# A change to a kernel

A Trainium2 kernel in Tile. Each change is traced through the code before it is run; then its result is given, and at the end why.

## The inputs

From the reference program:

~~~python
D_MODEL = 1024
BATCH = 1
SEQ = 1024
DEPTH = 1
GRID_W = 64
D_MIX = D_MODEL
D_CONV = D_MIX // 2
D_ATTN = D_MIX - D_CONV
HEAD_DIM = 64
N_HEADS = D_ATTN // HEAD_DIM
CONV_WIDTH = 31
NA_ROWS = 8
NA_COLS = 16
D_FF = -(-8 * D_MODEL // (3 * 256)) * 256
D_IN = 2 * D_CONV + 3 * D_ATTN
EPS = 1e-6
kernel_name = "hybrid_conformer_conv_neighbourhood_attn_block"
_drawn_inputs = setup_inputs
def setup_inputs(seed: int = 0) -> dict:
    key = jax.random.key(seed)
    ks = jax.random.split(key, 16)
    f32 = jnp.float32
    n = lambda k, shape, s: (jax.random.normal(k, shape, f32) * s).astype(f32)
    return {
        "x": n(ks[0], (BATCH, SEQ, D_MODEL), 1.0),
        "norm1_g": 1.0 + n(ks[1], (DEPTH, D_MODEL), 0.02),
        "w_in": n(ks[2], (DEPTH, D_MODEL, D_IN), D_MODEL ** -0.5),
        "q_norm_g": 1.0 + n(ks[3], (DEPTH, HEAD_DIM), 0.02),
        "k_norm_g": 1.0 + n(ks[4], (DEPTH, HEAD_DIM), 0.02),
        "rpb": n(ks[5], (DEPTH, N_HEADS, 2 * NA_ROWS - 1, 2 * NA_COLS - 1), 0.1),
        "dw_kernel": n(ks[6], (DEPTH, CONV_WIDTH, D_CONV), CONV_WIDTH ** -0.5),
        "dw_bias": n(ks[7], (DEPTH, D_CONV), 0.02),
        "conv_ln_g": 1.0 + n(ks[8], (DEPTH, D_CONV), 0.02),
        "conv_ln_b": n(ks[9], (DEPTH, D_CONV), 0.02),
        "w_out": n(ks[10], (DEPTH, D_MIX, D_MODEL), D_MIX ** -0.5),
        "norm2_g": 1.0 + n(ks[11], (DEPTH, D_MODEL), 0.02),
        "w_gate": n(ks[12], (DEPTH, D_MODEL, D_FF), D_MODEL ** -0.5),
        "w_up": n(ks[13], (DEPTH, D_MODEL, D_FF), D_MODEL ** -0.5),
        "w_down": n(ks[14], (DEPTH, D_FF, D_MODEL), D_FF ** -0.5),
    }
def setup_inputs(seed=0):
    import zlib
    import numpy as np
    out = dict(_drawn_inputs(seed))
    spreads = {}
    factors = {'norm1_g': 5.151,
     'q_norm_g': 8.0,
     'k_norm_g': 8.0,
     'rpb': 5.783,
     'dw_bias': 11.391,
     'conv_ln_g': 19.796,
     'conv_ln_b': 19.197,
     'norm2_g': 4.093}
    for name, (base, spread) in spreads.items():
        noise = np.random.default_rng([zlib.crc32(name.encode()), seed]).standard_normal(out[name].shape)
        drawn = base * np.exp(spread * noise) if base else spread * noise
        out[name] = __import__('jax').numpy.asarray(drawn.astype(out[name].dtype))
    for name, factor in factors.items():
        out[name] = (out[name] * factor).astype(out[name].dtype)
    return out
~~~

## The kernel

This version passes the check below. Parts that the changes do not touch are left out, as marked.

~~~python
import numpy as np
import concourse.bass as bass
import concourse.tile as tile
from concourse import bacc, bass_utils, mybir
F32 = mybir.dt.float32
F32R = mybir.dt.float32r
AF = mybir.ActivationFunctionType
OP = mybir.AluOpType
PSUM = bass.MemoryType.PSUM
P = 128
D = 1024
S = 1024
KB = D // P
DC = 512
NH = 8
HD = 64
CW = 31
FF = 2816
FB = FF // P
EPS = 1e-6
NEG = -1e30
GW = 64
AR = 12
SIDE = (16, 17, 18, 19, 20, 21, 22)
WIN = ((0, 24, 8), (8, 32, 0), (24, 32, 0), (40, 24, 0))
def layout(v):
# ... lines 27 to 29 left out
    qkv = w_in[:, 2 * DC:].reshape(4, 2, P, 3, 512).transpose(3, 0, 2, 1, 4)
    gu = np.stack([f["w_gate"], f["w_up"]]).reshape(2, KB, P, FB, P).transpose(3, 0, 2, 1, 4)
    wd = f["w_down"].reshape(FB, P, D)
    par = np.concatenate([
        f["norm1_g"].reshape(KB, P).T,
# ... lines 35 to 37 left out
        f["conv_ln_b"].reshape(4, P).T,
        np.concatenate([f["q_norm_g"]] * 2)[:, None],
        np.concatenate([f["k_norm_g"]] * 2)[:, None],
        f["norm2_g"].reshape(KB, P).T,
    ], axis=1)
    xt = f["x"].T.reshape(4, 2, P, 2, 512).transpose(3, 0, 2, 1, 4)
    out = {
# ... lines 45 to 49 left out
        "qkv": qkv.reshape(3, 4, P, 1024),
        "wo": f["w_out"],
        "gu": gu.reshape(FB, 2, P, KB * P),
        "wd": wd,
        "rpb": f["rpb"],
# ... lines 55 to 57 left out
def body(tc, a):
    from contextlib import ExitStack
    with ExitStack() as ctx:
        build(ctx, tc, a)
def build(ctx, tc, a):
    nc = tc.nc
    pe, act, dve, pool = nc.tensor, nc.scalar, nc.vector, nc.gpsimd
    sb = ctx.enter_context(tc.tile_pool(name="sb", bufs=1))
    ps = ctx.enter_context(tc.tile_pool(name="ps", bufs=1, space=PSUM))
    ctx.enter_context(tc.manual_schedule())
    dr = ctx.enter_context(tc.tile_pool(name="dr", bufs=1, space=bass.MemoryType.DRAM))
    def T(tag, shape, bufs, name, dt=F32):
        return sb.tile(shape, dt, tag=tag, bufs=bufs, name=name)
    def G(name, dt=F32):
        return T("G", [P, 1024], 21, name, dt)
    def R(name):
        return T("R", [P, 1024], 3, name)
    def H(name, dt=F32):
        return T("H", [P, 4096], 7, name, dt)
    def ST(name, dt=F32):
        return T("st", [P, 512], 5, name, dt)
    def SM(name, n=8):
        return T("sm", [P, 8], 16, name)[:, :n]
    def mm(name):
        return ps.tile([P, 512], F32, tag="mm", bufs=4, name=name)
    def tp(name):
        return ps.tile([P, 512], F32, tag="tp", bufs=2, name=name)
    def cv(name):
        return ps.tile([P, 1024], F32, tag="cv", bufs=1, name=name)
    def split(hi, lo, src, sub=(pool,)):
        act.copy(hi, src)
        n = src.shape[-1] // len(sub)
        for i, eng in enumerate(sub):
            sl = slice(i * n, (i + 1) * n)
            eng.tensor_tensor(*[w[..., sl] for w in (lo, src, hi.bitcast(F32))], OP.subtract)
    def mac(acc, l, r, start, stop):
        (lh, ll), (rh, rl) = l, r
        pe.matmul(acc, lh, rh, start=start, stop=False, skip_group_check=True)
        pe.matmul(acc, lh, rl, start=False, stop=False, skip_group_check=True)
        pe.matmul(acc, ll, rh, start=False, stop=stop, skip_group_check=True)
    def lr(w):
        return w[:, :512], w[:, 512:]
    woven = []
    def weave():
        if woven:
            woven.pop(0)()
    def unravel():
        while woven:
            weave()
    chunks, raws = [], {}
    pos = [0, 0]
    def want(src, name, dst, sub=(pool,)):
        chunks.append((src, name, dst, sub))
    def issue():
        if pos[0] < len(chunks):
            src, name, _, _ = chunks[pos[0]]
            if pos[0] not in raws:
                raws[pos[0]] = R(name + "r")
            d = raws[pos[0]]
            if len(src.shape) == 3:
                d = d.rearrange("p (k m) -> p k m", k=src.shape[1])
            sl = slice(512 if name == "wk0" else 0, None)
            nc.sync.dma_start(d[:, sl], src[:, sl])
            pos[0] += 1
    def take(n=1, ahead=True):
        for _ in range(n):
            i = pos[1]
            while pos[0] <= i:
                issue()
            _, _, dst, sub = chunks[i]
            hi, lo = dst()
            split(hi, lo, raws.pop(i), sub)
            pos[1] += 1
            if ahead and pos[0] < i + 4:
                issue()
    def take_parts(jobs, n=4, sub=pool):
        i = pos[1]
        hi, lo = chunks[i][2]()
        w = 1024 // n
        def part(o):
            sl = slice(o, o + w)
            split(hi[:, sl], lo[:, sl], raws[i][:, sl], (sub,))
            if o + w == 1024:
                raws.pop(i)
                issue()
        pos[1] += 1
        jobs.extend(lambda o=o: part(o) for o in range(0, 1024, w))
    def g_pair(name, into):
        def dst():
            hl = (G(name + "h", F32R), G(name + "l", F32R))
            into.append(hl)
            return hl
        return dst
    def quad(name, into):
        held, n = [], [0]
        def dst():
            if not held:
                held.append(H(name, F32R))
            o = n[0] * 2048
            n[0] += 1
            hl = (held[0][:, o:o + 1024], held[0][:, o + 1024:o + 2048])
            into.append(hl)
            return hl
        return dst
# ... lines 162 to 164 left out
    for k2 in range(4):
        want(a["qkv"][1, k2], f"wk{k2}", wkq if k2 < 2 else g_pair(f"wk{k2}", wn[1]), (dve, pool))
    for c in range(4):
        for i in (1, 0):
            want(a["ag"][4 * i + c], f"ag{i}{c}", g_pair(f"ag{i}{c}", wag[i, c]))
    for n in (0, 2):
        for k2 in range(4):
            want(a["qkv"][n, k2], f"w{n}{k2}", w0q if n == 0 and k2 < 2 else g_pair(f"w{n}{k2}", wn[n]))
    wo, woq = {}, []
    def wo_dst(d, k0):
        def dst():
            if (d, k0 // 4) == (1, 1):
                if not woq:
                    woq.append(H(f"wo{d}{k0}", F32R))
                o = k0 % 4 * 1024
                hl = (woq[0][:, o:o + 1024], woq[0][:, o + 1024:o + 2048])
            else:
                hl = (G(f"wo{d}{k0}h", F32R), G(f"wo{d}{k0}l", F32R))
            for j in range(2):
                wo[d, k0 + j] = [w[:, j * 512:(j + 1) * 512] for w in hl]
            return hl
        return dst
    for d in range(2):
        for k0 in (4, 6, 0, 2):
            want(a["wo"][k0 * P:(k0 + 2) * P, d * 512:(d + 1) * 512].rearrange("(k p) m -> p k m", p=P),
                 f"wo{d}{k0}", wo_dst(d, k0), (pool,) * 4 if d == 0 and k0 < 4 else (pool,))
    hT = [[H(f"hT{h}{w}", F32R).rearrange("p (k s) -> p k s", s=512) for w in range(2)] for h in range(2)]
    x_t, xr = {}, {}
    FIRST, SECOND, ALL = slice(0, 256), slice(256, 512), slice(0, 512)
    def load_x(t):
        x_t[t] = G(f"x{t}")
        nc.sync.dma_start(x_t[t], a["x"][t * P:(t + 1) * P, :])
    def load_xt(h, kp, sl):
        if (h, kp) not in xr:
            xr[h, kp] = G(f"xt{h}{kp}").rearrange("p (k s) -> p k s", s=512)
        ks = slice(1, 2) if (h, kp, sl) == (0, 0, FIRST) else slice(0, 2)
        nc.sync.dma_start(xr[h, kp][:, ks, sl], a["xt"][h, kp][:, ks, sl])
    xr[0, 0] = G("xt00").rearrange("p (k s) -> p k s", s=512)
    raws[0] = R("wk0r")
    ones = ST("ones")[:, :P]
    ident = T("ident", [P, P], 1, "ident")
    par = T("par", [P, 154], 1, "par")
    one = T("one", [P, 1], 1, "one")
    xa = ST("xa")[:, :258]
    nc.sync.dma_start(xa, a["xa"])
    nc.scalar.dma_start(raws[0][:, :512], chunks[0][0][:, :512])
# ... lines 211 to 219 left out
    qg, kg, g2 = par[:, 144:145], par[:, 145:146], par[:, 146:154]
    eps = T("eps", [P, 1], 1, "eps")
    dve.memset(eps, EPS)
    dve.memset(one, 1.0)
    warm = SM("warm", 1)
    act.activation(warm, eps, AF.Sqrt)
    pool.memset(ones, 1.0)
    run_up = tp("up")
    for _ in range(9):
        pe.matmul(run_up[:, :P], ones, ones, start=True, stop=True)
    pool.affine_select(ident, ones, pattern=[[-1, P]], compare_op=OP.is_equal, fill=0.0,
                       base=0, channel_multiplier=1)
    qgs = T("qgs", [P, 1], 1, "qgs")
    t1 = [dr.tile([NH, 16, 15, ncol], F32, name=f"t1{ty}") for ty, ncol in enumerate((24, 32, 24))]
    tf = {(rh, ty): dr.tile([16, 8, NH, AR * t1[ty].shape[-1]], F32, name=f"tf{rh}{ty}")
          for rh in range(2) for ty in range(3)}
    def rstd_of(ss, scale, name):
        n = ss.shape[-1]
        sd = SM(name + "d", n)
        act.activation(sd, ss, AF.Sqrt, bias=eps, scale=scale)
        r = SM(name + "r", n)
        dve.reciprocal(r, sd)
        return r
    r1 = T("r1", [P, 8], 1, "r1")
    def h_split(h, k, sl):
        src, g = xr[h, k // 2][:, k % 2, sl], g1[:, k:k + 1]
        if (h, sl) == (0, FIRST) and k < 2:
            g = xa[:, 256 + k:257 + k]
            if k == 0:
                src = xa[:, :256]
        hi, lo = [w[:, k, sl] for w in hT[h]]
        act.activation(hi, src, AF.Copy, scale=g)
        dve.scalar_tensor_tensor(lo, src, g, hi.bitcast(F32), OP.mult, OP.subtract)
    def bn_sum(t, ss=None):
        st, mv = T("bn", [P, 2, 6], 2, f"sb{t}"), SM(f"sv{t}", 2)
        ss = SM(f"s1{t}", 1) if ss is None else ss
        for i in range(2):
            dve.bn_stats(st[:, i], x_t[t][:, i * 512:(i + 1) * 512])
        dve.bn_aggr(mv, st)
        dve.scalar_tensor_tensor(ss, mv[:, 0:1], mv[:, 0:1], mv[:, 1:2], OP.mult, OP.add)
        return ss, 1.0
    def sq_sum(t, ss=None):
        ss = SM(f"s1{t}", 1) if ss is None else ss
        act.activation(cv(f"j{t}"), x_t[t], AF.Square, accum_out=ss)
        return ss, 1.0 / D
    def stats1(t):
        root1(t, *(bn_sum if t % 2 else sq_sum)(t))
    def root1(t, ss, scale):
        n = ss.shape[-1]
        sd = SM(f"sd1{t}", n)
        act.activation(sd, ss, AF.Sqrt, bias=eps, scale=scale)
        dve.reciprocal(r1[:, t:t + n], sd)
    rb = []
    def r_rows(h):
        if not rb:
            rb.append(G("rb"))
        pt = tp(f"rb{h}")
        for i in range(4):
            pe.transpose(pt[:, i * P:(i + 1) * P], r1[:, 4 * h + i:4 * h + i + 1].to_broadcast([P, P]), ident)
        dve.tensor_copy(rb[0][:, h * 512:(h + 1) * 512], pt)
    def nat(n, t, bank=mm):
        z = bank(f"z{n}{t}")
        h, o = divmod(t * P, 512)
        for k in range(KB):
            mac(z, [q[:, k, o:o + P] for q in hT[h]],
                [q[:, (k % 2) * 512:(k % 2) * 512 + 512] for q in wn[n][k // 2]], k == 0, k == KB - 1)
            weave()
        return z
    u = []
    def span(t):
        lo, hi = max(0, 15 - t), min(S, S + 15 - t)
        return slice(lo, hi), slice(lo + t - 15, hi + t - 15)
# ... lines 292 to 329 left out
    def side():
        next(sides, None)
    conv = conv_taps()
    def pump(n):
        for _ in range(n):
            if not next(conv, False):
                return
# ... lines 337 to 350 left out
    def head_scale(n, t, z, sd):
        r = SM(f"r{n}{t}")
        dve.reciprocal(r, sd)
        zn = ST(f"zn{n}{t}")
        dve.scalar_tensor_tensor(zn.rearrange("p (h d) -> p h d", d=HD), z.rearrange("p (h d) -> p h d", d=HD),
                                 r1[:, t:t + 1], r[:, :, None].to_broadcast([P, NH, HD]), OP.mult, OP.mult)
        return zn
# ... lines 358 to 368 left out
    vd = dr.tile([S, 512], F32, name="vd")
    def value_out(t, z):
        vs = ST(f"vs{t}")
        act.activation(vs, z, AF.Copy, scale=r1[:, t:t + 1])
        nc.scalar.dma_start(vd[t * P:(t + 1) * P, :], vs)
    pend = []
    def step(post=None, n_taps=4):
        todo = pend[:]
        pend.clear()
# ... lines 378 to 385 left out
    def head_post(n, t, z, lag=7):
        def f(n_taps):
            sd = head_sq(n, t, z)
            pump(2 + {(1, 5): 3, (0, 1): 2}.get((n, t), 0))
            zn = head_scale(n, t, z, sd)
            pump(1)
            woven.extend([lambda: None] * lag)
            woven.append(lambda: head_T(n, t, zn))
        return f
    def glu_step(c, h, part, accs, extra=None):
        acc = accs[part] = mm(f"gl{c}{h}{part}")
        w = [q.rearrange("p (k m) -> p k m", m=P) for q in wag[1 - part, c][0]]
# ... lines 398 to 402 left out
        def gate(n_taps):
            sg = accs["sg"] = ST(f"sg{c}{h}")
            row = rb[0][:, h * 512:(h + 1) * 512]
            dve.tensor_tensor(sg, acc, row, OP.mult)
            act.activation(sg, sg, AF.Sigmoid)
            pump(2 if (c, h) == (1, 0) else 1)
            dve.tensor_tensor(sg, sg, row, OP.mult)
            pump(n_taps - 2)
        def val(n_taps):
            if h == 0:
                u.append([G(f"u{c}"), False])
            dve.tensor_tensor(u[c][0][:, h * 512:(h + 1) * 512], acc, accs["sg"], OP.mult)
            u[c][1] = h == 1
            pump(3)
# ... lines 417 to 421 left out
        def fill1(ty):
            n = 15 * t1[ty].shape[-1]
            nc.sync.dma_start(t1[ty].rearrange("h j u b -> (h j) (u b)"), neg[:, :n])
        def fill2(rh, ty):
            n = 3 * AR * t1[ty].shape[-1] if ty != 1 else 2 * AR * 32
            for o in range(0, NH * AR * t1[ty].shape[-1], n):
                w = min(n, NH * AR * t1[ty].shape[-1] - o)
                nc.sync.dma_start(tf[rh, ty].rearrange("j i h c -> (j i) (h c)")[:, o:o + w], neg[:, :w])
        def run(ty, j):
            b0, shift = ((max(j - 8, 0), 15), (j, 7), (min(j, 8), 7))[ty]
            o = b0 - j + shift
            nc.sync.dma_start(t1[ty][:, j, :, b0:b0 + 16], a["rpb"][:, :, o:o + 16])
        def rows_of(rh, ty, i):
            ncol = t1[ty].shape[-1]
            a0 = max(i - 4, 0) if rh == 0 else min(i, 4)
            u0 = a0 - i + (7 if rh == 0 else 3)
            nc.sync.dma_start(tf[rh, ty][:, i, :, a0 * ncol:(a0 + 8) * ncol],
                              t1[ty][:, :, u0:u0 + 8, :].rearrange("h j u b -> j h (u b)"))
# ... lines 440 to 448 left out
    def behind(n=6):
        for _ in range(n):
            if aside_dma:
                aside_dma.pop(0)()
    def project(n, t, post):
        z = nat(n, t)
        step(post(n, t, z))
    zs = [mm(f"z1{t}") for t in range(4)]
    def four(kp, js, ts):
        for j, t in ((j, t) for j in js for t in ts):
            k = 2 * kp + j
            mac(zs[t], [q[:, k, t * P:(t + 1) * P] for q in hT[0]],
                [q[:, j * 512:(j + 1) * 512] for q in wn[1][kp]], k == 0, k == KB - 1)
# ... lines 462 to 508 left out
        woven[at_] = lambda k=k: h_split(1, k, ALL)
# ... lines 510 to 565 left out
    at = []
# ... lines 567 to 589 left out
    def score_exp(i, hh):
        e = es[i][:, hh]
        act.activation(e, e, AF.Exp, bias=mx.pop((i, hh)), scale=-1.0, accum_out=sums[i][:, hh:hh + 1])
    def both(i, s):
        for hh in range(2):
            score_max(i, hh, s)
            score_exp(i, hh)
    def score_norm(i):
        rs = sums.pop(i)
        dve.reciprocal(rs, rs)
        for hh in range(2):
            pool.tensor_scalar(es[i][:, hh], es[i][:, hh], rs[:, hh:hh + 1], 1.0, op0=OP.mult, op1=OP.mult)
    def flip(i):
        s_, hp = divmod(i, 4)
        m = 4 * WIN[order[s_][1]][1]
        if i % 2 == 0:
            cvs[i] = cv(f"p{i}")
        pp[i] = lr(cvs[i]) if i % 2 == 0 else [mm(f"p{i}{hh}") for hh in range(2)]
        for hh, pt in enumerate(pp[i]):
            for g in range(3):
                pe.transpose(pt[:m, g * P:(g + 1) * P], es[i][:, hh, g * m:(g + 1) * m], ident)
    def flip_out(i, hh=None):
        m = 4 * WIN[order[i // 4][1]][1]
        w = et[i][:m, :, :384]
        pTs[i] = [w[:, h].rearrange("p (n q) -> p n q", q=P) for h in range(2)]
        if hh is None:
            dve.tensor_copy(w, cvs[i].rearrange("p (h n) -> p h n", h=2)[:m, :, :384])
        else:
            act.copy(w[:, hh], pp[i][hh][:m, :384])
# ... lines 619 to 628 left out
    def at_of(s_):
        rh, cb = order[s_]
        o = rh * 512 + cb * P
        return [w[:, :, o:o + P] for w in at]
    def evac_hi(s_):
        if not at:
            at.extend(H(f"at{w}", F32R).rearrange("p (k s) -> p k s", s=S) for w in range(2))
        act.copy(at_of(s_)[0], os_[s_])
    def evac_lo(s_):
        hi, lo = at_of(s_)
        dve.tensor_tensor(lo, os_[s_], hi.bitcast(F32), OP.subtract)
    def value(t):
        z = nat(2, t, mm if t < 6 else tp)
        step(lambda n_taps: (value_out(t, z), pump(n_taps)))
    jobs = []
    def load_window(cb):
        load_vw(cb, 0, 1)
        load_vw(cb, 2, 3)
# ... lines 647 to 668 left out
    def second():
        both(2, score_mm(2))
        score_norm(2)
# ... lines 672 to 678 left out
    xd = dr.tile([KB, P, S], F32, name="xd")
    cm, xT, acc = [], {}, {}
    OUTER, INNER = "outer", "inner"
    def cols(w, sel):
        if sel == OUTER:
            return w.rearrange("p (b q) -> p b q", b=4)[:, 0:4:3]
        return w[:, P:3 * P] if sel == INNER else w
    def proj(m, h, ks, sel=None, every=1):
        out = cols(acc[m, h], sel)
        for n, k in enumerate(ks):
            r = [cols((w[:, k] if k < 4 else w[:, k - 4])[:, h * 512:(h + 1) * 512], sel) for w in (cm if k < 4 else at)]
            mac(out, [w[:, m % 4 * P:m % 4 * P + P] for w in wo[m // 4, k]], r, k == 4 and sel != INNER, k == 3)
            if n % every == every - 1:
                weave()
    def conv_T(t):
        y = cv(f"y{t}")[:, :512] if t in (0, 3) else tp(f"y{t}")
        for c in range(4):
            pe.transpose(y[:, c * P:(c + 1) * P], u[c][0][:, t * P:(t + 1) * P], ident)
        return y
# ... lines 698 to 721 left out
    def conv_silu(h, c):
        y = tp(f"z{h}{c}")
        for i in range(4):
            pe.transpose(y[:, i * P:(i + 1) * P], xh[4 * h + i][:, c * P:(c + 1) * P], ident)
        act.activation(y, y, AF.Silu, bias=lnb[:, c:c + 1], scale=lng[:, c:c + 1])
        hi, lo = [w[:, c, h * 512:(h + 1) * 512].rearrange("p (b j i) -> p b j i", b=4, j=16) for w in cm]
        split(hi, lo, y.rearrange("p (i b j) -> p b j i", b=4, j=16), (dve,))
    xh = []
    def load_xT(m):
        xT[m] = G(f"xT{m}")
        nc.sync.dma_start(xT[m], a["xp"][m])
    def resid(m, h):
        w = xT[m][:, h * 512:(h + 1) * 512]
        dve.tensor_tensor(w, acc[m, h], w, OP.add)
        nc.sync.dma_start(xd[m][:, h * 512:(h + 1) * 512], w)
    def fill(m, *ks):
        if not acc:
            act.activation(warm, eps, AF.Sqrt)
        if (m, 0) not in acc:
            acc[m, 0] = mm(f"pj{m}0")
        proj(m, 0, ks, OUTER)
# ... lines 743 to 795 left out
    conv_stats(0, conv_T(0))
    woven.extend([lambda: (weigh(31), evac_hi(7), evac_lo(7)), lambda: conv_stats(1, conv_T(1)), lambda: None])
    for t in range(2, 8):
        woven.extend([lambda t=t: conv_stats(t, conv_T(t)), lambda: None])
    ATTN, CONV = (4, 5, 6, 7), (0, 1, 2, 3)
    take()
    for m in range(2):
        proj(m, 0, ATTN, INNER, 2)
    take()
    for m in range(2, 4):
        acc[m, 0] = mm(f"pj{m}0")
        proj(m, 0, ATTN)
    cc = cv("pj01")
    acc[0, 1], acc[1, 1] = cc[:, :512], cc[:, 512:]
    proj(0, 1, ATTN)
    act.activation(warm, eps, AF.Silu)
    conv_silu(0, 0)
    proj(1, 1, ATTN)
    for m in range(6):
        load_xT(m)
    later = [(0, c) for c in range(1, 4)] + [(1, c) for c in range(4)]
    woven.extend(lambda q=q: conv_silu(*q) for q in later)
    for h, ms_ in ((0, range(4)), (1, (0, 1))):
        for k in CONV:
            for m in ms_:
                proj(m, h, (k,), None, 1 + (m + 1) % 2)
        for m in ms_:
            resid(m, h)
        if h == 0:
            take(2)
    for m in range(6, 8):
        load_xT(m)
    take(2)
    ssum, rn, rows = {}, {}, {}
    def square(m, h, eng=pool):
        sq = ST(f"sq2{m}{h}")
        act.activation(sq, xT[m][:, h * 512:(h + 1) * 512], AF.Square)
        if h not in ssum:
            ssum[h] = sq
        else:
            eng.tensor_tensor(ssum[h], ssum[h], sq, OP.add)
    def token_sums(h):
        pt = tp(f"ss{h}")
        for t in range(4):
            pe.matmul(pt[:, t:t + 1], ssum[h][:, t * P:(t + 1) * P], one, start=True, stop=True)
        sd, rn[h] = SM(f"r2{h}d", 4), SM(f"r2{h}r", 4)
        act.activation(sd, pt[:, :4], AF.Sqrt, bias=eps, scale=1.0 / D)
        dve.reciprocal(rn[h], sd)
    def token_rows(h):
        rows[h] = tp(f"rw{h}")
        for t in range(4):
            pe.transpose(rows[h][:, t * P:(t + 1) * P], rn[h][:, t:t + 1].to_broadcast([P, P]), ident)
    def norm2(k, h):
        w = xT[k][:, h * 512:(h + 1) * 512]
        dve.scalar_tensor_tensor(w, w, g2[:, k:k + 1], rows[h], OP.mult, OP.mult)
    HK, QF = KB // 2, FB // 2
    raw_gu, top, tsum = {}, {}, {}
    def load_gu(i, j):
        if i < FB:
            raw_gu[i, j] = R(f"gu{i}{j}")
            nc.sync.dma_start(raw_gu[i, j], a["gu"][ms[i], j])
    def t_sums(i, ns):
        (b11, b21), (b12, b22) = lr(raw_gu[i, 0]), lr(raw_gu[i, 1])
        for n in ns:
            if n in (1, 3):
                tsum[i, n // 2] = G(f"ts{i}{n}")
            o = lr(tsum[i, (n - 1) // 2])[(n - 1) % 2]
            l, r = ((b12, b11), (b22, lr(tsum[i, 0])[0]), (b22, b12), (b21, lr(tsum[i, 0])[1]))[n - 1]
            dve.tensor_tensor(o, l, r, OP.subtract)
    ORDER = ("m1", "m6", "m7", "m2", "m5", "m4", "m3")
    ms = [m + h * QF for m in range(QF) for h in range(2)]
    products = [(i, p) for p in ("m1", "m2", "m7", "m4", "m6", "m5", "m3") for i in range(2)]
    PARTS = {"m1": {-7: ("P1", "P6"), -5: ("P2", "P5", "P7"), -3: ("P3", "P4")},
             "m2": {-1: ("P1", "P6"), 0: ("P2", "P5", "P7"), 2: ("P3", "P4")}}
    FIRST_I = {"m1": 4, "m2": 6}
    parted = lambda i, p: i >= FIRST_I.get(p, FB)
    products += [(i, p) for i in range(2, FB) for p in ORDER if not parted(i, p)]
    starts = {i: products.index((i, "m6")) for i in range(2, FB, 2)}
    parts_at = {}
    for i, n0 in starts.items():
        for m, at_ in PARTS.items():
            for o, g in at_.items() if parted(i, m) else ():
                parts_at.setdefault(n0 + o, []).append((m, i, g))
    LEAD = {"load": 2, "P1": -2, "P6": -2, "P7": -2, "P4": -1}
    tasks = [(n, ip) for n, ip in enumerate(products)]
    for n, gs in parts_at.items():
        for m, i, g in gs:
            tasks += [(n - LEAD[q] - 0.5, (m, i, q)) for q in (("load",) if "P1" in g else ()) + g if q in LEAD]
    tasks.sort(key=lambda w: w[0])
    quad, raw4, sum4 = {}, {}, {}
    def prep_part(m, i, p):
        j, o = (m, i), 512 * (m == "m2")
        if p == "load":
            raw4[j] = G(f"qr{i}{m}")
            for b in range(2):
                nc.sync.dma_start(raw4[j][:, b * 512:(b + 1) * 512], a["gu"][ms[i + b], 0][:, o:o + 512])
            return
        w = raw4[j]
        w11, w12, w21, w22 = [w[:, o:o + 256] for o in range(0, 1024, 256)]
        if p == "P1":
            quad[j, 0] = lr(G(f"qa{i}{m}", F32R))
            split(*quad[j, 0], w[:, :512], (pool,))
        elif p == "P6":
            sum4[j] = G(f"qs{i}{m}")
            s1, s2, s3, s4 = [sum4[j][:, o:o + 256] for o in range(0, 1024, 256)]
            for o, l, r, op in ((s1, w21, w22, OP.add), (s2, s1, w11, OP.subtract),
                                (s3, w11, w21, OP.subtract), (s4, w12, s2, OP.subtract)):
                dve.tensor_tensor(o, l, r, op)
            quad[j, 1] = lr(G(f"qb{i}{m}", F32R))
            split(*quad[j, 1], sum4[j][:, :512], (pool,))
        elif p == "P7":
            quad[j, 2] = lr(G(f"qc{i}{m}", F32R))
            split(*quad[j, 2], sum4[j][:, 512:], (pool,))
        else:
            t = ST(f"qd{i}{m}", F32R)
            quad[j, 3] = t[:, :256], t[:, 256:]
            split(*quad[j, 3], w22, (pool,))
    tok_raw, tok4, tmp4, pair_sl = {}, {}, {}, [None]
    def quarter_of(m, q):
        k, c = divmod(q, 2)
        k = 2 * k + HK * (m == "m2")
        return [w[:, k:k + 2, c * 256:c * 256 + 256] for w in h2]
    def tok_full(m, q):
        if (m, q // 2) not in tok_raw:
            tok_raw[m, q // 2] = G(f"qt{m}{q // 2}").rearrange("p (c k s) -> p c k s", c=2, s=256)
        hi, lo = quarter_of(m, q)
        pool.tensor_tensor(tok_raw[m, q // 2][:, q % 2], hi.bitcast(F32), lo.bitcast(F32), OP.add)
    def tok_sum(m, n):
        x11, x12, x21, x22 = [tok_raw[m, g][:, c] for g in range(2) for c in range(2)]
        o, l, r = {1: (x11, x12, x11), 3: (x12, x22, x12), 2: (x22, x22, x11), 4: (x21, x21, x22)}[n]
        dve.tensor_tensor(o, l, r, OP.subtract)
    def tok_split(m, n):
        g, c = {1: (0, 0), 2: (1, 1), 3: (0, 1), 4: (1, 0)}[n]
        if n == 4:
            tok4[m, n] = quarter_of(m, 1)
        else:
            t = G(f"qT{n}{m}", F32R).rearrange("p (w k s) -> p w k s", w=2, s=256)
            tok4[m, n] = [t[:, 0], t[:, 1]]
        split(*tok4[m, n], tok_raw[m, g][:, c], (pool,))
    TOK = {6: (tok_full, "m1", 0), 8: (tok_full, "m1", 3), 9: (tok_full, "m1", 2), 10: (tok_full, "m1", 1),
           11: (tok_sum, "m1", 1), 12: (tok_sum, "m1", 3), 15: (tok_sum, "m1", 2), 16: (tok_split, "m1", 2),
           17: (tok_sum, "m1", 4), 19: (tok_split, "m1", 1), 20: (tok_split, "m1", 3), 21: (tok_split, "m1", 4),
           22: (tok_full, "m2", 0), 23: (tok_full, "m2", 3), 25: (tok_full, "m2", 1), 27: (tok_full, "m2", 2),
           28: (tok_sum, "m2", 1), 30: (tok_sum, "m2", 3), 31: (tok_split, "m2", 3), 32: (tok_sum, "m2", 2),
           33: (tok_split, "m2", 1), 34: (tok_split, "m2", 2), 36: (tok_sum, "m2", 4), 37: (tok_split, "m2", 4)}
    def part(m, i, p):
        j = (m, i)
        if p == "P1":
            tmp4[j] = ST(f"qu{i}{m}"), {}
        t, banks = tmp4[j]
        w = {"P1": 0, "P2": 0, "P6": 1, "P5": 1, "P3": 1}.get(p, 2)
        if p in ("P1", "P6", "P7"):
            banks[w] = (tp if w == 2 else mm)(f"q{i}{w}{m}")
        acc = banks[w][:, :256]
        q, h = {"P1": (0, 0), "P2": (0, 1), "P5": (1, 0), "P6": (1, 1), "P7": (2, 0), "P3": (2, 1), "P4": (3, 0)}[p]
        l = [w[:, h * 256:h * 256 + 256] for w in quad[j, q]]
        n = {"P5": 1, "P6": 2, "P7": 3, "P4": 4}.get(p)
        r = tok4[m, n] if n else quarter_of(m, {"P1": 0, "P2": 2, "P3": 3}[p])
        for k in range(2):
            mac(acc, [w[:, k * P:(k + 1) * P] for w in l], [w[:, k] for w in r],
                k == 0 and p in ("P1", "P6", "P7"), k == 1)
        c1, u = t[:, :256], t[:, 256:]
        if p == "P2":
            if m == "m1":
                gt[i], gt[i + 1] = G(f"g{i}"), G(f"g{i + 1}")
            else:
                sl[i], sl[i + 1] = lr(cv(f"sl{i}"))
        to = gt if m == "m1" else sl
        o = {"P2": lambda: to[i][:, :256], "P3": lambda: to[i][:, 256:512], "P4": lambda: to[i + 1][:, :256],
             "P5": lambda: to[i + 1][:, 256:512], "P7": lambda: to[i + 1][:, 256:512], "P1": lambda: c1,
             "P6": lambda: u}[p]()
        r = gt[i + 1][:, 768:] if m == "m2" else o
        if p in ("P1", "P2"):
            act.copy(o, acc)
        else:
            dve.tensor_tensor(r if p == "P5" else o, acc, {"P4": u, "P7": r}.get(p, c1), OP.add)
        if m == "m2" and p in ("P3", "P4"):
            b = i + (p == "P4")
            dve.tensor_tensor(sl[b], sl[b], gt[b][:, :512], OP.add)
            act.activation(sl[b], sl[b], AF.Silu)
    def prep(n=1, upto=None):
        while tasks and (n > 0 if upto is None else tasks[0][0] <= upto):
            n -= 1
            job = tasks.pop(0)[1]
            if len(job) == 3:
                prep_part(*job)
                continue
            i, p = job
            if i > 1 and p == ("m6" if parted(i, "m1") else "m1"):
                t_sums(i, (1, 2))
            elif i > 1 and p == ("m7" if parted(i, "m1") else "m6"):
                t_sums(i, (3, 4))
            b = {"m1": (0, 0), "m2": (0, 1), "m3": (1, 1)}.get(p)
            m = {"m5": 0, "m6": 1, "m7": 2, "m4": 3}.get(p)
            src = lr(raw_gu[i, b[0]])[b[1]] if b else lr(tsum[i, m // 2])[m % 2]
            top[i, p] = lr(G(f"t{i}{p}", F32R))
            split(*top[i, p], src, (dve,) if i < 2 and p in ("m1", "m2", "m6", "m5") else (pool,))
            if (i, p) == (0, "m2"):
                load_gu(1, 1)
            if (i, p) == (1, "m7"):
                load_gu(2, 0)
            if (i, p) == (0, "m3"):
                load_gu(2, 1)
            if (i, p) == (1, "m3"):
                load_gu(3, 0)
            if i > 1 and p == ("m7" if parted(i, "m2") else "m2"):
                load_gu(i + 1, 1)
            if i > 1 and p == "m3":
                load_gu(i + 2, 0)
    sop = {}
    h2 = [H(f"h2{w}", F32R).rearrange("p (k s) -> p k s", s=512) for w in range(2)]
    def block(r, k):
        return xT[k % HK + HK * (r[1] == "2")][:, 512 * (r[0] == "2"):512 * (r[0] == "2") + 512]
    def left(n, k, sub=pool):
        if n not in sop:
            q = H(n, F32R).rearrange("p (w k s) -> p w k s", w=2, s=512)
            sop[n] = [[q[:, h, i] for i in range(HK)] for h in range(2)]
        o, l, r, op = {"S3": ("21", "11", "21", OP.subtract), "A22": ("22", "22", "22", None),
                       "S2": ("22", "22", "21", OP.subtract), "S1": ("11", "22", "11", OP.add),
                       "S4": ("12", "12", "22", OP.subtract)}[n]
        if op is not None:
            dve.tensor_tensor(block(o, k), block(l, k), block(r, k), op)
        split(sop[n][0][k], sop[n][1][k], block(o, k), (sub,))
    def h2_one(k):
        norm2(k, 0)
        split(h2[0][:, k], h2[1][:, k], xT[k][:, :512])
    for i, j in ((0, 0), (0, 1), (1, 0)):
        load_gu(i, j)
    units = [(m, 0) for m in range(4, 8)] + [(m, 1) for m in range(2, 8)]
    for m in range(4):
        square(m, 0)
    beside = {(2, 5): [lambda: token_sums(0)], (3, 1): [lambda: token_rows(0)],
              (4, 5): [lambda: t_sums(0, (1, 2))], (5, 5): [lambda: t_sums(0, (3, 4))],
              (7, 3): [lambda: t_sums(1, (1, 2))], (7, 5): [lambda: t_sums(1, (3, 4))]}
    for kb, at_ in enumerate(((3, 3), (3, 7), (4, 3), (4, 7), (5, 3), (5, 7), (6, 3), (6, 7))):
        beside.setdefault(at_, []).append(lambda kb=kb: h2_one(kb))
    for m, h in units:
        for n in range(KB):
            woven.append(lambda fs=beside.get((m, n), ()) if h else (): [f() for f in fs])
        acc[m, h] = mm(f"pj{m}{h}")
        proj(m, h, ATTN + CONV)
        unravel()
        resid(m, h)
        square(m, h, pool if (m, h) != (7, 1) else dve)
        if (m, h) == (4, 0):
            for t in range(2):
                square(t, 1)
        if h == 1 and m in (3, 4, 5, 6):
            prep()
    sop["A11"], sop["A12"] = ([[w[:, o + k] for k in range(HK)] for w in h2] for o in (0, HK))
    sd = dr.tile([QF, P, 7 * 512], F32, name="sd")
    LEFT = {"m1": "A11", "m2": "A12", "m3": "S4", "m4": "A22", "m5": "S1", "m6": "S2", "m7": "S3"}
    gt, bank, sl, u2, late = {}, {}, {}, {}, []
    def product(i, p):
        w = {"m1": "A", "m2": "A", "m7": "D", "m4": "D"}.get(p, "B")
        alone = p == "m2" and parted(i, "m1")
        first = p in ("m1", "m6", "m7") or alone
        if alone:
            if i % 2 == 0:
                pair_sl[0] = lr(cv(f"A{i}"))
            bank[i, w] = pair_sl[0][i % 2]
        elif first:
            bank[i, w] = (tp if w == "D" and i > 1 else mm)(f"{w}{i}")
        acc, (th, tl), s = bank[i, w], top.pop((i, p)), sop[LEFT[p]]
        for k in range(HK):
            mac(acc, [q[:, k * P:(k + 1) * P] for q in (th, tl)], [s[h][k] for h in range(2)],
                k == 0 and first, k == HK - 1)
            weave()
        return acc
    def gate2(i, acc):
        dve.tensor_tensor(acc, acc, u2[i], OP.add)
        act.activation(acc, acc, AF.Silu)
    def up2(i, r, acc):
        dve.tensor_tensor(r, acc, r, OP.mult)
        keep(i, 1, r)
    def evac(i, p, acc):
        if p == "m1":
            gt[i] = G(f"g{i}")
        l, r = lr(gt[i])
        if p == "m1":
            (act.copy if i else dve.tensor_copy)(l, acc)
        elif p == "m6":
            u2[i] = ST(f"u2{i}")
            dve.tensor_tensor(u2[i], acc, l, OP.add)
            if i < 2:
                gate2(i, bank[i, "D"])
        elif p == "m2":
            sl[i] = ST(f"sl{i}") if i < 2 else acc
            if parted(i, "m1"):
                dve.tensor_tensor(acc, acc, l, OP.add)
            act.activation(sl[i], acc, AF.Silu)
        elif p in ("m5", "m7"):
            dve.tensor_tensor(r, acc, l if p == "m7" else r, OP.add)
            if i < 2 and p == "m5":
                up2(i, r, bank[i, "D"])
        elif p == "m3":
            dve.tensor_tensor(l, acc, l, OP.add)
            dve.tensor_tensor(l, sl[i], l, OP.mult)
            keep(i, 0, l)
        elif i > 1:
            gate2(i, acc)
            late.append(lambda: up2(i, r, acc))
    kept = {}
    def keep(i, j, w):
# ... lines 1100 to 1105 left out
        if all((2 * k + hh, jj) in seen for hh in range(2) for jj in range(2)):
            g11, g21, g12, g22 = kept[0, 0], kept[0, 1], kept[1, 0], kept[1, 1]
            q = [G(f"sd{k}{n}") for n in range(2)]
            (s1, s2), (s3, s4) = lr(q[0]), lr(q[1])
            def f(n):
                o, x, y, op = ((s1, g21, g22, OP.add), (s2, s1, g11, OP.subtract),
                               (s3, g11, g21, OP.subtract), (s4, g12, s2, OP.subtract))[n]
                dve.tensor_tensor(o, x, y, op)
                if n in (1, 3):
                    nc.sync.dma_start(sd[k][:, n // 2 * 1024:n // 2 * 1024 + 1024], q[n // 2])
            extra.extend(lambda n=n: f(n) for n in range(4))
    seen, extra = set(), []
    SEQ = ("m1", "m2", "m6", "m5", "m7", "m3", "m4")
    COL = {"m1": 4, "m2": 5, "m6": 1, "m5": 0, "m7": 2, "m3": 3, "m4": 6}
    items = [(p, k) for p in SEQ for k in range(QF)]
    wd, sraw, blk, t2, ops, om = {}, {}, {}, {}, {}, {}
    def load_wd(k, h):
        if k not in wd:
            if k < 18:
                wd[k] = G(f"wd{k}")
            else:
                if k == 18:
                    om["wd"] = H("wdh")
                wd[k] = om["wd"][:, (k - 18) * 1024:(k - 17) * 1024]
        nc.sync.dma_start(wd[k][:, h * 512:(h + 1) * 512], a["wd"][k, :, h * 512:(h + 1) * 512])
    def load_item(n):
# ... lines 1132 to 1134 left out
        if n % 2 == 0:
            sraw[n // 2] = R(f"sr{n}")
        w = lr(sraw[n // 2])[n % 2]
        nc.sync.dma_start(w, sd[k][:, COL[p] * 512:(COL[p] + 1) * 512])
        if p == "m1":
            load_wd(k, 0)
        if p == "m2":
            load_wd(k + QF, 0)
            load_wd(k, 1)
        if p == "m6":
            load_wd(k + QF, 1)
    def t2_at(k):
        if 0 not in t2:
            t2[0] = H("t2")
        return (t2[0] if k < 8 else om["m1"])[:, k % 8 * 512:k % 8 * 512 + 512]
    def prep_item(n):
        if n >= len(items):
            return
        p, k = items[n]
        load_item(n + 4)
        if n % 2 == 0:
            blk[n // 2] = H(f"op{n}", F32R).rearrange("p (n w s) -> p n w s", n=2, s=512)
        q = blk[n // 2][:, n % 2]
        w1, w2 = wd[k], wd.get(k + QF)
        if p == "m2":
            dve.tensor_tensor(w1[:, :512], w1[:, 512:], w1[:, :512], OP.subtract)
        if p == "m6":
            dve.tensor_tensor(t2_at(k), w2[:, 512:], w1[:, :512], OP.subtract)
        if p == "m7":
            dve.tensor_tensor(w1[:, 512:], w2[:, 512:], w1[:, 512:], OP.subtract)
        if p == "m4":
            dve.tensor_tensor(w2[:, :512], w2[:, :512], t2_at(k), OP.subtract)
        src = {"m1": lambda: w1[:, :512], "m2": lambda: w2[:, :512], "m3": lambda: w2[:, 512:],
               "m4": lambda: w2[:, :512], "m5": lambda: w1[:, :512], "m7": lambda: w1[:, 512:],
               "m6": lambda: t2_at(k)}[p]()
        split(q[:, 0], q[:, 1], lr(sraw[n // 2])[n % 2], (dve,))
        split(q[:, 2], q[:, 3], src, (dve,))
        ops[n] = q
    n_prep = [0]
    def prep_items(n):
        for _ in range(n):
            prep_item(n_prep[0])
            n_prep[0] += 1
    after = {0: lambda: (token_sums(1), act.activation(warm, eps, AF.Silu)),
             1: lambda: [(norm2(k, 1), left("S3", k)) for k in range(HK)],
             2: lambda: [(norm2(k + HK, 1), left("A22", k)) for k in range(HK)],
             3: lambda: [left("S2", k, dve) for k in range(HK)],
             5: lambda: [left("S1", k) for k in range(HK)],
             7: lambda: [left("S4", k) for k in range(HK)]}
    for n, (i, p) in enumerate(products):
        if n == 1:
            woven.extend([lambda: None, lambda: token_rows(1)])
        pacc = product(i, p)
        evac(i, p, pacc)
        if n in after:
            after[n]()
        if late and p != "m4":
            late.pop(0)()
        due = extra and p in ("m2", "m5", "m7", "m6", "m3")[:5 if parted(i, "m2") else 4]
        if due and not parted(i, "m1"):
            extra.pop(0)()
        for m, i0, g in parts_at.get(n, ()):
            for q in g:
                part(m, i0, q)
        if n < 6:
            prep((1, 1, 1, 1, 1, 1)[n])
        else:
            prep(upto=n + 4)
        if due and parted(i, "m1"):
            extra.pop(0)()
        if n in TOK:
            TOK[n][0](*TOK[n][1:])
        if i == FB - 1 and p == "m7":
            for q in range(4):
                load_item(q)
        if i == FB - 1 and p in ("m5", "m4", "m3"):
            prep_items(1 + (p == "m5"))
    while late:
        late.pop(0)()
    while extra:
        extra.pop(0)()
    GA = [mm(f"A{t}d") for t in range(4)]
    GB = [tp("B0d"), tp("B1d"), *lr(cv("B2d"))]
    res = {}
    def load_res(p, t):
        tok, d = {"m2": (0, 0), "m3": (0, 1), "m4": (1, 0), "m7": (1, 1)}[p]
        res[p, t] = ST(f"res{p}{t}")
        nc.sync.dma_start(res[p, t], xd[4 * d + t][:, tok * 512:(tok + 1) * 512])
    def store(p, t, w, queue=None, o=0):
        tok, d = {"m2": (0, 0), "m3": (0, 1), "m4": (1, 0), "m7": (1, 1)}[p]
        o += tok * 512
        (queue or (nc.scalar if p == "m4" else nc.sync)).dma_start(a["out"][4 * d + t][:, o:o + w.shape[-1]], w)
    def quarter(w, o, t):
        return w[:, o + t * 512:o + t * 512 + 512]
    def finish(p, t):
        acc = (GA if p in ("m1", "m2", "m7", "m4") else GB)[t]
        if p == "m1":
            if t == 0:
                om["m1"] = H("om1")
            (dve.tensor_copy, act.copy)[t % 2](quarter(om["m1"], 2048, t), acc)
        elif p == "m2":
            dve.tensor_tensor(res[p, t], acc, res[p, t], OP.add)
            store(p, t, res[p, t])
        elif p == "m6":
            if t == 0:
                om["u"] = H("ou")
            dve.tensor_tensor(quarter(om["u"], 0, t), acc, quarter(om["m1"], 2048, t), OP.add)
        elif p == "m5":
            dve.tensor_tensor(quarter(om["u"], 2048, t), acc, quarter(om["m1"], 2048, t), OP.add)
        else:
            w = {"m7": quarter(om["u"], 2048, t), "m3": quarter(om["m1"], 2048, t), "m4": quarter(om["u"], 0, t)}[p]
            dve.tensor_tensor(w, acc, w, OP.add)
            if (p, t) != (SEQ[-1], 3):
                store(p, t, w)
    def add_res(p, t):
        w = {"m7": quarter(om["u"], 2048, t), "m3": quarter(om["m1"], 2048, t), "m4": quarter(om["u"], 0, t)}[p]
        pool.tensor_tensor(w, w, res[p, t], OP.add)
    def down(n, t):
        p, k = items[n]
        acc, q = (GA if p in ("m1", "m2", "m7", "m4") else GB)[t], ops[n]
        mac(acc, [q[:, 2 + h, t * P:(t + 1) * P] for h in range(2)], [q[:, h] for h in range(2)],
            k == 0 and p in ("m1", "m6", "m7"), k == QF - 1)
    for s, p in enumerate(SEQ):
        for k in range(QF - 2):
            n = s * QF + k
# ... lines 1260 to 1262 left out
            if p == "m2" and k < 4:
                load_res(p, k)
            for q, at_, k0 in (("m7", "m7", 0), ("m4", "m7", 4), ("m3", "m3", 0)):
                if p == at_ and 0 <= k - k0 < 4:
                    load_res(q, k - k0)
                if p == at_ and 0 <= k - k0 - 2 < 4:
                    add_res(q, k - k0 - 2)
# ... lines 1270 to 1282 left out
        acc, part_ = GB[half][:, :256], slice(half * 256, half * 256 + 256)
# ... lines 1284 to 1289 left out
def kernel(**inputs):
# ... lines 1291 to 1293 left out
    for k, v in arrays.items():
        ins[f"in_{k}"] = v
        aps[k] = nc.dram_tensor(f"in_{k}", v.shape, mybir.dt.from_np(v.dtype), kind="ExternalInput").ap()
    aps["out"] = nc.dram_tensor("out_0_dram", (KB, P, S), F32, kind="ExternalOutput").ap()
# ... lines 1298 to 1303 left out
~~~

## The check

Each version is built for the chip and then run in the instruction-level simulator with its race detector on. The run must end, and the outputs must be finite and agree with the reference within bounds. A version can fail by a data race, a semaphore race, a deadlock, NaN or inf, wrong values, a read of memory that it has not written, or a refusal by the build. The simulator fills memory that was never written with NaN and refuses most reads of bytes that still belong to an earlier tile. Tile gives a tile its slot at its first write; tiles of one tag take their slots in the order in which the code first writes them, while other ready work may be reordered; a deadlock over slots is found when the kernel is built.

## Change 1, to the kernel above

~~~diff
--- before.py
+++ after.py
@@ -71,13 +71,13 @@
     def G(name, dt=F32):
         return T("G", [P, 1024], 21, name, dt)
     def R(name):
-        return T("R", [P, 1024], 3, name)
+        return T("R", [P, 1024], 4, name)
     def H(name, dt=F32):
         return T("H", [P, 4096], 7, name, dt)
     def ST(name, dt=F32):
         return T("st", [P, 512], 5, name, dt)
     def SM(name, n=8):
-        return T("sm", [P, 8], 16, name)[:, :n]
+        return T("sm", [P, 8], 12, name)[:, :n]
     def mm(name):
         return ps.tile([P, 512], F32, tag="mm", bufs=4, name=name)
     def tp(name):
@@ -187,7 +187,7 @@
     for d in range(2):
         for k0 in (4, 6, 0, 2):
             want(a["wo"][k0 * P:(k0 + 2) * P, d * 512:(d + 1) * 512].rearrange("(k p) m -> p k m", p=P),
-                 f"wo{d}{k0}", wo_dst(d, k0), (pool,) * 4 if d == 0 and k0 < 4 else (pool,))
+                 f"wo{d}{k0}", wo_dst(d, k0), (pool,) * 4 if d == 0 and k0 < 4 else (dve,) if d == 1 else (pool,))
     hT = [[H(f"hT{h}{w}", F32R).rearrange("p (k s) -> p k s", s=512) for w in range(2)] for h in range(2)]
     x_t, xr = {}, {}
     FIRST, SECOND, ALL = slice(0, 256), slice(256, 512), slice(0, 512)
@@ -822,10 +822,9 @@
         for m in ms_:
             resid(m, h)
         if h == 0:
-            take(2)
+            take(4)
     for m in range(6, 8):
         load_xT(m)
-    take(2)
     ssum, rn, rows = {}, {}, {}
     def square(m, h, eng=pool):
         sq = ST(f"sq2{m}{h}")
@@ -864,12 +863,13 @@
             dve.tensor_tensor(o, l, r, OP.subtract)
     ORDER = ("m1", "m6", "m7", "m2", "m5", "m4", "m3")
     ms = [m + h * QF for m in range(QF) for h in range(2)]
-    products = [(i, p) for p in ("m1", "m2", "m7", "m4", "m6", "m5", "m3") for i in range(2)]
+    products = [(i, p) for i0 in (0, 2) for p in ("m1", "m2") for i in (i0, i0 + 1)]
+    products += [(i, p) for p in ("m7", "m4", "m6", "m5", "m3") for i in range(2)]
     PARTS = {"m1": {-7: ("P1", "P6"), -5: ("P2", "P5", "P7"), -3: ("P3", "P4")},
              "m2": {-1: ("P1", "P6"), 0: ("P2", "P5", "P7"), 2: ("P3", "P4")}}
     FIRST_I = {"m1": 4, "m2": 6}
     parted = lambda i, p: i >= FIRST_I.get(p, FB)
-    products += [(i, p) for i in range(2, FB) for p in ORDER if not parted(i, p)]
+    products += [(i, p) for i in range(2, FB) for p in ORDER if not parted(i, p) and (i > 3 or p not in ("m1", "m2"))]
     starts = {i: products.index((i, "m6")) for i in range(2, FB, 2)}
     parts_at = {}
     for i, n0 in starts.items():
@@ -877,7 +877,7 @@
             for o, g in at_.items() if parted(i, m) else ():
                 parts_at.setdefault(n0 + o, []).append((m, i, g))
     LEAD = {"load": 2, "P1": -2, "P6": -2, "P7": -2, "P4": -1}
-    tasks = [(n, ip) for n, ip in enumerate(products)]
+    tasks = [(n - 3 * ((n < 18) and ip[1] == "m3"), ip) for n, ip in enumerate(products)]
     for n, gs in parts_at.items():
         for m, i, g in gs:
             tasks += [(n - LEAD[q] - 0.5, (m, i, q)) for q in (("load",) if "P1" in g else ()) + g if q in LEAD]
@@ -932,8 +932,8 @@
             t = G(f"qT{n}{m}", F32R).rearrange("p (w k s) -> p w k s", w=2, s=256)
             tok4[m, n] = [t[:, 0], t[:, 1]]
         split(*tok4[m, n], tok_raw[m, g][:, c], (pool,))
-    TOK = {6: (tok_full, "m1", 0), 8: (tok_full, "m1", 3), 9: (tok_full, "m1", 2), 10: (tok_full, "m1", 1),
-           11: (tok_sum, "m1", 1), 12: (tok_sum, "m1", 3), 15: (tok_sum, "m1", 2), 16: (tok_split, "m1", 2),
+    TOK = {9: (tok_full, "m1", 0), 10: (tok_full, "m1", 3), 11: (tok_full, "m1", 2), 12: (tok_full, "m1", 1),
+           13: (tok_sum, "m1", 1), 14: (tok_sum, "m1", 3), 15: (tok_sum, "m1", 2), 16: (tok_split, "m1", 2),
            17: (tok_sum, "m1", 4), 19: (tok_split, "m1", 1), 20: (tok_split, "m1", 3), 21: (tok_split, "m1", 4),
            22: (tok_full, "m2", 0), 23: (tok_full, "m2", 3), 25: (tok_full, "m2", 1), 27: (tok_full, "m2", 2),
            28: (tok_sum, "m2", 1), 30: (tok_sum, "m2", 3), 31: (tok_split, "m2", 3), 32: (tok_sum, "m2", 2),
@@ -981,27 +981,17 @@
                 prep_part(*job)
                 continue
             i, p = job
-            if i > 1 and p == ("m6" if parted(i, "m1") else "m1"):
-                t_sums(i, (1, 2))
-            elif i > 1 and p == ("m7" if parted(i, "m1") else "m6"):
-                t_sums(i, (3, 4))
+            if i > 1 and p in ("m6", "m7"):
+                t_sums(i, (1, 2) if p == "m6" else (3, 4))
             b = {"m1": (0, 0), "m2": (0, 1), "m3": (1, 1)}.get(p)
             m = {"m5": 0, "m6": 1, "m7": 2, "m4": 3}.get(p)
             src = lr(raw_gu[i, b[0]])[b[1]] if b else lr(tsum[i, m // 2])[m % 2]
             top[i, p] = lr(G(f"t{i}{p}", F32R))
             split(*top[i, p], src, (dve,) if i < 2 and p in ("m1", "m2", "m6", "m5") else (pool,))
-            if (i, p) == (0, "m2"):
-                load_gu(1, 1)
-            if (i, p) == (1, "m7"):
-                load_gu(2, 0)
-            if (i, p) == (0, "m3"):
-                load_gu(2, 1)
-            if (i, p) == (1, "m3"):
-                load_gu(3, 0)
-            if i > 1 and p == ("m7" if parted(i, "m2") else "m2"):
-                load_gu(i + 1, 1)
-            if i > 1 and p == "m3":
+            if p == ("m7" if i in (2, 3) or parted(i, "m2") else "m2"):
                 load_gu(i + 2, 0)
+            if p == "m3":
+                load_gu(i + 2, 1)
     sop = {}
     h2 = [H(f"h2{w}", F32R).rearrange("p (k s) -> p k s", s=512) for w in range(2)]
     def block(r, k):
@@ -1019,14 +1009,14 @@
     def h2_one(k):
         norm2(k, 0)
         split(h2[0][:, k], h2[1][:, k], xT[k][:, :512])
-    for i, j in ((0, 0), (0, 1), (1, 0)):
+    for i, j in ((0, 0), (0, 1), (1, 0), (1, 1)):
         load_gu(i, j)
     units = [(m, 0) for m in range(4, 8)] + [(m, 1) for m in range(2, 8)]
     for m in range(4):
         square(m, 0)
     beside = {(2, 5): [lambda: token_sums(0)], (3, 1): [lambda: token_rows(0)],
               (4, 5): [lambda: t_sums(0, (1, 2))], (5, 5): [lambda: t_sums(0, (3, 4))],
-              (7, 3): [lambda: t_sums(1, (1, 2))], (7, 5): [lambda: t_sums(1, (3, 4))]}
+              (6, 4): [lambda: t_sums(1, (1, 2))], (6, 5): [lambda: t_sums(1, (3, 4))]}
     for kb, at_ in enumerate(((3, 3), (3, 7), (4, 3), (4, 7), (5, 3), (5, 7), (6, 3), (6, 7))):
         beside.setdefault(at_, []).append(lambda kb=kb: h2_one(kb))
     for m, h in units:
@@ -1045,7 +1035,7 @@
     sop["A11"], sop["A12"] = ([[w[:, o + k] for k in range(HK)] for w in h2] for o in (0, HK))
     sd = dr.tile([QF, P, 7 * 512], F32, name="sd")
     LEFT = {"m1": "A11", "m2": "A12", "m3": "S4", "m4": "A22", "m5": "S1", "m6": "S2", "m7": "S3"}
-    gt, bank, sl, u2, late = {}, {}, {}, {}, []
+    gt, bank, sl, u2, late, pair_b = {}, {}, {}, {}, [], []
     def product(i, p):
         w = {"m1": "A", "m2": "A", "m7": "D", "m4": "D"}.get(p, "B")
         alone = p == "m2" and parted(i, "m1")
@@ -1055,7 +1045,12 @@
                 pair_sl[0] = lr(cv(f"A{i}"))
             bank[i, w] = pair_sl[0][i % 2]
         elif first:
-            bank[i, w] = (tp if w == "D" and i > 1 else mm)(f"{w}{i}")
+            if w == "B" and i < 2:
+                if i == 0:
+                    pair_b.extend(lr(cv("B01")))
+                bank[i, w] = pair_b[i]
+            else:
+                bank[i, w] = (tp if w == "D" and i > 1 else mm)(f"{w}{i}")
         acc, (th, tl), s = bank[i, w], top.pop((i, p)), sop[LEFT[p]]
         for k in range(HK):
             mac(acc, [q[:, k * P:(k + 1) * P] for q in (th, tl)], [s[h][k] for h in range(2)],
@@ -1175,15 +1170,15 @@
         for _ in range(n):
             prep_item(n_prep[0])
             n_prep[0] += 1
-    after = {0: lambda: (token_sums(1), act.activation(warm, eps, AF.Silu)),
-             1: lambda: [(norm2(k, 1), left("S3", k)) for k in range(HK)],
-             2: lambda: [(norm2(k + HK, 1), left("A22", k)) for k in range(HK)],
-             3: lambda: [left("S2", k, dve) for k in range(HK)],
-             5: lambda: [left("S1", k) for k in range(HK)],
-             7: lambda: [left("S4", k) for k in range(HK)]}
+    after = {1: lambda: act.activation(warm, eps, AF.Silu),
+             2: lambda: [(norm2(k, 1), left("S3", k)) for k in range(HK)],
+             3: lambda: [(norm2(k + HK, 1), left("A22", k, dve)) for k in range(HK)],
+             4: lambda: [left("S2", k, dve) for k in range(HK)],
+             9: lambda: [left("S1", k) for k in range(HK)],
+             11: lambda: [left("S4", k) for k in range(HK)]}
     for n, (i, p) in enumerate(products):
-        if n == 1:
-            woven.extend([lambda: None, lambda: token_rows(1)])
+        if n in (1, 2):
+            woven.extend([lambda: None, lambda n=n: (token_sums, token_rows)[n - 1](1)])
         pacc = product(i, p)
         evac(i, p, pacc)
         if n in after:
@@ -1196,8 +1191,8 @@
         for m, i0, g in parts_at.get(n, ()):
             for q in g:
                 part(m, i0, q)
-        if n < 6:
-            prep((1, 1, 1, 1, 1, 1)[n])
+        if n < 8:
+            prep()
         else:
             prep(upto=n + 4)
         if due and parted(i, "m1"):
~~~

### Trace

1. Hunks in order.
- Tag `R` goes 3→4 slots (+4096 B per partition); `sm` goes 16→12 (−128 B).
- The `wo` d=1 splits move to `dve`.
- `take(4)` after h=0 replaces two `take(2)`; touches R, G, H.
- `products`: m1/m2 of i=0..3 come first; banks A2, A3 (`mm`) open early.
- `tasks`: the two early m3 splits move three earlier.
- `TOK` m1 entries shift to n=9..14.
- `prep`: new triggers for `t_sums` and `load_gu`.
- Four `load_gu` up front; `t_sums(1)` moves to unit 6.
- `pair_b`: B0, B1 move to `cv`.
- `after`, woven `token_sums`/`token_rows` and `prep` counts are renumbered.

2. SBUF bytes per partition. G 86016, R 16384, H 114688, st 10240 give 227328. ident 512, par 616→640, one/eps/qgs/r1 128, bn about 128, sm 384 add 1792, total 229120. The Trainium skill, "SBUF — State Buffer", gives 224 KiB active (229376 B), about 208 KiB after the descriptor scratch. The passing version already holds 225152 B, so the full 16 KiB scratch is not reserved here. The margin against 229376 is 256 B. Further tiles and the setup in `kernel` are left out, so the fit is not settled. The `sm` users score_max, head_sq and conv_stats are also left out, so 12 slots cannot be counted.

3. `take(4)`. k0=4,6 go to `woq` (H); k0=0,2 take four G tiles. Live G: 8 for wo d=0, xT0..5, plus 4 is 18; xT6, xT7 make 20 of 21. The seven `conv_silu` jobs are consumed in the h=0 loop, where `every`=1 for odd m gives 8 weaves. The `dve` subtract has SBUF operands only and starts at partition 0. No fault.

4. New `products`: n0 (0,m1), 1 (1,m1), 2 (0,m2), 3 (1,m2), 4 (2,m1), 5 (3,m1), 6 (2,m2), 7 (3,m2), 8–9 m7, 10–11 m4, 12–13 m6, 14–15 m5, 16–17 m3, 18 (2,m6), 19 (2,m7), 20 (2,m5), 21 (2,m4), 22 (2,m3), 23–27 the same for i=3, 28 (4,m6). `starts[4]`=28 as before, so the m1 parts of i=4 stay at n=21, 23, 25.

5. Is every `top` ready, and every raw loaded? Four preps in the unit loop cover tasks 0–3. n0..n7 cover tasks 4–11. n8 preps (0,m6); n9 preps (1,m6) and (0,m3); n10 preps (0,m5) and (1,m3); n14 preps (2,m6).
- gu20 is loaded at (0,m2), unit 5, after `t_sums(0,(3,4))` at (5,5), so gu00 is free.
- gu30 is loaded at unit 6, after (6,4) and (6,5), so gu10 is free.
- gu21 and gu31 follow the m3 splits at n9 and n10, ahead of `t_sums(2,(1,2))` at n14.
- gu40 follows (2,m7), whose `t_sums(2,(3,4))` is the last reader of gu20. gu41 follows (2,m3).
R never exceeds four live tiles, and each read has its load written before it.

6. Left operands. `token_sums(1)` runs in the second weave of n1 and `token_rows(1)` in the second weave of n2, before `norm2(k, 1)` in `after[2]`. The in-place chain S3, A22, S2, S1, S4 keeps its order and is written at n=2, 3, 4, 9, 11. First uses are n=8, 10, 12, 14, 16. `tok_split` m1 4 overwrites part of `h2` at n21; the last whole m1 product is n5. H holds two `h2` plus five, which is 7.

7. G through the opening. The count is 20 during unit 7 and 16 after it. It is 17 at n0, 18 at n1–n3, 19 at n4 and 20 at n5. It falls to 18 by n7 as `tsum[i,1]` is freed, and `left("S1")` at n9 frees xT0..3. The peak stays under 21.

8. `cv`. `B01` is [P,1024] fp32, two banks, one per i. Each gets `start` at m6, k=0, and its own bank only is cleared, per the Trainium skill, "PSUM — Partial Sum Buffer". It lives n12–n17; the next `cv` tile is `A4` at n30. `tp`: D2 lives n19–n22, q42 n23–n25, D3 n24–n27, so two at most.

9. `mm`, four slots. For i≥2, `sl[i] = ST(...) if i < 2 else acc`, so the Silu result stays in bank A until `dve.tensor_tensor(l, sl[i], l, OP.mult)` at m3.
- A0 and A1 are freed at n2 and n3.
- A2 lives n4–n22; A3 lives n5–n27.
- D0 and D1 live n8–n14 and n9–n15, which makes four with A2 and A3.
- B2 opens at n18 and accumulates m6, m5, m3, so it lives to n22.
At n21 `parts_at` runs P1 and P6, and `banks[w] = (tp if w == 2 else mm)` takes `mm` for both. Live tiles: A2, A3, B2, q40, and q41 asks for a fifth slot. In the passing order n21 was (3,m1) with A2 and B2 freed at n20, so A3, q40, q41 and B3 made exactly four.

10. What can free a slot for q41? q40 is next used and freed by P2 at n23. A3 waits for n27. A2 and B2 are freed by the evacuation of (2,m3), which needs the n22 matmuls. Those matmuls are written after P6's matmuls on the PE, and their DVE evacuation is written after P6's DVE add. The Trainium skill, "TensorE: Matmul & The Clock Gate", states that matmuls run in program order and that the DVE queue is strict FIFO. If the streams are emitted in written order, P6 waits for a slot that only later PE work releases, which is a cycle.

11. Can reordering break the cycle? Product n22 writes the existing B2, uses a `top` split at n18, and first-writes no `mm` tile. It could therefore be hoisted above P6 if ready work is moved. The kernel enters `tc.manual_schedule()`, and what that permits is not settled here. Every other count traced (R, G, H, `mm`, `tp`, `cv`) fits in written order, and n21 is the one place that does not.

12. Remaining places. `extra` jobs of pair 0 pop at n18, 19, 20, 23, and those of pair 1 at n28–31; `keep` is partly left out. `st` holds sl0 and sl1 plus short-lived u2 tiles, under five. The `Silu` warm-up in `after[1]` only writes `warm`.

13. Weighing. No race, stale read or wrong value turned up. The space total is 256 B under the physical limit on the printed tiles, so a refusal is possible but not shown. The one fault the printed lines show is five live `mm` tiles at n21 against `bufs=4`, with the release written behind the waiting P6. It is not certain on every schedule, since hoisting product n22 would clear it. The forecast is a slot deadlock found at build, with a pass as the next most likely outcome.

Verdict before the run: it deadlocks (chance of passing: 33 in 100).

### Result

The version deadlocked.

~~~text
DeadlockException: Deadlock detected!
Tile q41m1_4509 (needed by I-4510, InstMatmult from kernel.py::95) is waiting for a slot of tag 'mm' of pool 'ps' (bufs=4); all of that tag's slots are held by A2_4093, A3_4124, B2_4404, q40m1_4501.
If the tiles on a line above must be live at the same time, raise bufs= for their tag or give some of them another tag.
  line 1293, in kernel: with tile.TileContext(nc) as tc:
~~~

## Trying a fix

Step 9 of the trace found this fault. The four holders in the message are its live `mm` tiles at n21: `A2`, `A3`, `B2` and `q40`; `q41m1` is the fifth request. A repair must let `A2` and `A3` go at (2,m2) and (3,m2), so their Silu results need `st` tiles.

~~~diff
--- before.py
+++ after.py
@@ -1076,5 +1076,5 @@
                 gate2(i, bank[i, "D"])
         elif p == "m2":
-            sl[i] = ST(f"sl{i}") if i < 2 else acc
+            sl[i] = ST(f"sl{i}") if i < 4 else acc
             if parted(i, "m1"):
                 dve.tensor_tensor(acc, acc, l, OP.add)
~~~

`A2` and `A3` end at n6 and n7, leaving `B2`, `q40` and `q41` at n21. The `st` tag peaks at its five slots at n12, with `sl0` to `sl3` and `u20`; `u21` follows once `u20` is read. At n23, `sl3`, `qu`, `qd` and `u23` make four. SBUF does not grow. The left-out part of `keep` and later hidden faults remain the risk, a moderate one. Chance of passing: 82 in 100.

The patched version passed the check.

The run confirms that with `i < 4` every tag gets its slots, `st` included; the patched version was not run on a chip. The patch cures the fault for the check and keeps every hunk of the change. It gives up `st` slack: at n12 all five slots are held, so `u21` waits for `u20`. The words "must let `A2` and `A3` go" were too strict: by the count, one `mm` tile fewer at n21 is enough, so freeing either bank before n21 would do. Untested alternative: `cv`, free from n18 to n29, could hold `q40` and `q41`.

## Why change 1 failed

The rule that decides the case comes from the code and the message: at most four `mm` tiles may be live, and a release written after the waiting P6 matmul did not come in time, since the build did not hoist product n=22. Before the change the same lines were protected by order: `A2` and `B2` had ended at n=20, so the tiles open from n=21 were four.

On a chip. The build stops while the instructions are being ordered, so no program exists and nothing reaches a chip.

The trace in hindsight. Steps 9 and 10 decided it, and they hold. Step 2 left the fit open and rested on left-out lines, as did the `sm` count; the patched version keeps the pools of the failing one and passed, so both fit. Step 11's doubt is settled: product n=22 was not hoisted above P6, so step 13's hedge on schedules did not apply. Step 12 rested on the partly left-out `keep`, and the pass bears it out, even with two more `st` tiles.

To carry over. When a change moves accumulations earlier in a product order, recount the live tiles of each PSUM tag at every later allocation, including banks that keep an in-place result until a late reader. Under `tc.manual_schedule()`, a release written after the waiting matmul cannot be counted on to free the slot.
